# A change to a kernel

A Trainium2 kernel in raw Bass. Each change is traced through the code before it is run; then its result is given, and at the end why.

## The inputs

From the reference program:

~~~python
D_MODEL = 1024
BATCH = 1
SEQ = 512
DEPTH = 1
CHUNK = 64
N_META = 16
N_HEADS = 8
HEAD_DIM = 64
ATTN_WIDTH = N_HEADS * HEAD_DIM
Q_BLOCK = 128
POOL_WINDOWS = (2, 4, 8, 16)
POOL_GROUPS = len(POOL_WINDOWS)
POOL_WIDTH = D_MODEL // 2
POOL_GROUP_DIM = POOL_WIDTH // POOL_GROUPS
N_BRANCHES = 2
Q_OFF = 0
K_OFF = Q_OFF + ATTN_WIDTH
V_OFF = K_OFF + ATTN_WIDTH
F_OFF = V_OFF + ATTN_WIDTH
P_OFF = F_OFF + N_HEADS
G_OFF = P_OFF + POOL_WIDTH
IN_WIDTH = G_OFF + N_BRANCHES * D_MODEL
N_EXPERT_GROUPS = 4
EXPERTS_PER_GROUP = 8
EXPERT_HIDDEN = 256
TOP_K_EXPERTS = 2
RMS_EPS = 1e-6
kernel_name = "hybrid_fox_pool_hiermoe_block"
_drawn_inputs = setup_inputs
def setup_inputs(seed: int = 0) -> dict:
    key = jax.random.key(seed)
    ks = jax.random.split(key, 20)
    f32 = jnp.float32
    D, G, E, F = D_MODEL, N_EXPERT_GROUPS, EXPERTS_PER_GROUP, EXPERT_HIDDEN
    nrm = lambda k, shape, fan_in: jax.random.normal(k, shape, f32) * (fan_in ** -0.5)
    return {
        "x": jax.random.normal(ks[0], (BATCH, SEQ, D), f32),
        "meta_tokens": jax.random.normal(ks[1], (N_META, D), f32),
        "norm_mix_g": 1.0 + 0.05 * jax.random.normal(ks[2], (DEPTH, D), f32),
        "w_in": nrm(ks[3], (DEPTH, D, IN_WIDTH), D),
        "b_forget": jax.random.uniform(ks[4], (DEPTH, N_HEADS), f32, 3.0, 6.0),
        "q_norm_g": 1.0 + 0.05 * jax.random.normal(ks[5], (DEPTH, HEAD_DIM), f32),
        "k_norm_g": 1.0 + 0.05 * jax.random.normal(ks[6], (DEPTH, HEAD_DIM), f32),
        "w_up_attn": nrm(ks[7], (DEPTH, ATTN_WIDTH, D), ATTN_WIDTH),
        "w_pool": nrm(ks[8], (DEPTH, POOL_GROUPS, POOL_GROUP_DIM, POOL_GROUP_DIM), POOL_GROUP_DIM),
        "pool_scale": 1.0 + 0.1 * jax.random.normal(ks[9], (DEPTH, POOL_WIDTH), f32),
        "w_up_pool": nrm(ks[10], (DEPTH, POOL_WIDTH, D), POOL_WIDTH),
        "w_out": nrm(ks[11], (DEPTH, D, D), D),
        "norm_ffn_g": 1.0 + 0.05 * jax.random.normal(ks[12], (DEPTH, D), f32),
        "w_group": nrm(ks[13], (DEPTH, D, G), D),
        "b_group": 0.01 * jax.random.normal(ks[14], (DEPTH, G), f32),
        "w_router": nrm(ks[15], (DEPTH, D, G * E), D),
        "b_router": 0.01 * jax.random.normal(ks[16], (DEPTH, G * E), f32),
        "w1": nrm(ks[17], (DEPTH, G, E, D, F), D),
        "w3": nrm(ks[18], (DEPTH, G, E, D, F), D),
        "w2": nrm(ks[19], (DEPTH, G, E, F, D), F),
    }
def setup_inputs(seed=0):
    import zlib
    import numpy as np
    out = dict(_drawn_inputs(seed))
    spreads = {}
    factors = {'q_norm_g': 3.275, 'k_norm_g': 3.395, 'b_group': 3.49, 'b_router': 4.338}
    for name, (base, spread) in spreads.items():
        noise = np.random.default_rng([zlib.crc32(name.encode()), seed]).standard_normal(out[name].shape)
        drawn = base * np.exp(spread * noise) if base else spread * noise
        out[name] = __import__('jax').numpy.asarray(drawn.astype(out[name].dtype))
    for name, factor in factors.items():
        out[name] = (out[name] * factor).astype(out[name].dtype)
    return out
~~~

## The kernel

This version passes the check below. Parts that the changes do not touch are left out, as marked.

~~~python
import concourse.bass as bass
from concourse import mybir
F32 = mybir.dt.float32
F32R = mybir.dt.float32r
I32 = mybir.dt.int32
U32 = mybir.dt.uint32
ALU = mybir.AluOpType
ACT = mybir.ActivationFunctionType
AX = mybir.AxisListType
P = 128
D = 1024
KD = D // P
SEQ = 512
NT = SEQ // P
META = 16
L = META + SEQ
HEADS, DH = 8, 64
PAIRS = HEADS // 2
AW = HEADS * DH
NG, NE = 4, 8
EXPERTS = NG * NE
F = 256
CAP = 64
BLOCKS = SEQ // CAP
WINDOWS = (2, 4, 8, 16)
EPS = 1e-6
SKIP = 65536.0
Q_OFF, K_OFF, V_OFF = 0, AW, 2 * AW
F_OFF = 3 * AW
P_OFF = F_OFF + HEADS
G_OFF = P_OFF + AW
CP, CV, CK, CQ = range(4)
ORDER = (CK, CQ, CP, CV)
COLUMNS = (P_OFF, V_OFF, K_OFF, Q_OFF)
SLOTS = 4
ROUNDS = EXPERTS // SLOTS
BRANCH_K = (4, 5, 6, 7, 0, 1, 2, 3)
C_ID, C_TRI, C_TRS, C_ONE, C_MASK, C_SLOT = (P * i for i in range(6))
C_I8 = 6 * P
C_VA = C_I8 + NE
C_VB = C_VA + 2 * NT
C_HALF = C_VB + 2 * NT
C_END = C_HALF + 1
NB = len(WINDOWS)
HALF_L = L // 2
def constants():
    import numpy as np
    i = np.arange(P)
    c = np.zeros((P, C_END), np.float32)
    c[:, C_ID:C_ID + P] = i[:, None] == i[None, :]
    c[:, C_TRI:C_TRI + P] = i[:, None] <= i[None, :]
    c[:, C_TRS:C_TRS + P] = i[:, None] < i[None, :]
    c[:, C_ONE:C_ONE + P] = 1
    c[:, C_MASK:C_MASK + P] = np.where(i[None, :] <= i[:, None], 0.0, -1e30)
    c[:, C_SLOT:C_SLOT + P] = i[None, :] % CAP
    c[:, C_I8:C_I8 + NE] = np.arange(NE)
    for t in range(NT):
        for k in range(2):
            c[:, C_VA + 2 * t + k] = 2 * (P * t + i) + 1
            c[:, C_VB + 2 * t + k] = 2 * (P * t + i + SEQ * k) + 1
    c[:, C_HALF] = np.where(i < CAP, -1, 0)
    b = np.zeros((P, 3, NB, P), np.float32)
    for g, w in enumerate(WINDOWS):
        ago = i[None, :] - i[:, None]
        b[:, 0, g] = ((ago >= 0) & (ago < w)) / w - (ago == 0)
        b[:, 1, g] = (ago + P < w) / w
        b[:META, 2, g] = (ago[:META] + META < w) / w
    return {"consts": c, "bands": b.reshape(P, 3 * NB * P)}
class Chain:
    def __init__(self, eng, sem):
        self.eng, self.sem, self.base, self.k = eng, sem, 0, 0
    def __call__(self, ins):
        ins.then_inc(self.sem, 1)
        self.k += 1
        self.eng.wait_ge(self.sem, self.base + self.k)
    def settle(self, base):
        self.base, self.k = base, 0
def program(nc, x, meta_tokens, norm_mix_g, w_in, b_forget, q_norm_g, k_norm_g, w_up_attn, w_pool,
# ... lines 79 to 89 left out
    hn2_rows = nc.dram_tensor("hn2_rows", [2 * SEQ, D // 2], F32).ap()
    y_rows = nc.dram_tensor("y_rows", [4 * SEQ, D // 2], F32).ap()
    nf_rows = nc.dram_tensor("nf_rows", [HEADS, L], F32).ap()
    nf_pairs = nf_rows.rearrange("(q a) s -> q (a s)", a=2)
    BASE = 16512
    KB = 1024
    def sb(name, shape, at, dt=F32):
        return nc.alloc_sbuf_tensor_at(name, shape, dt, offset=BASE + int(at * KB))
    cst = sb("cst", [P, C_END], 0)
    ident = cst[:, C_ID:C_ID + P]
    tri = cst[:, C_TRI:C_TRI + P]
    tri_strict = cst[:, C_TRS:C_TRS + P]
    ones = cst[:, C_ONE:C_ONE + P]
    small = [3.25]
    def keep(name, shape, dt=F32):
        n = 1
        for s in shape[1:]:
            n *= s
        t = sb(name, shape, small[0], dt)
        small[0] += -(-n * 4 // 32) * 32 / KB
        assert small[0] <= 11
        return t
    w_rt = keep("w_rt", [P, KD, NG + EXPERTS])
# ... lines 113 to 159 left out
    QT = sb("QT", [P, SEQ], 31.5)
    KT = sb("KT", [P, L], 33.5)
# ... lines 162 to 184 left out
    hn2T = [sb(f"hn2T{i}", [P, KD, P], at) for i, at in enumerate((148, 152, 106.5, 110.5))]
    junk2 = sb("junk2", [P, 512], 156)
    rt = [114.5]
    def route(name, shape, dt=F32):
        n = 1
        for s in shape[1:]:
            n *= s
        t = sb(name, shape, rt[0], dt)
        rt[0] += -(-n * 4 // 32) * 32 / KB
        assert rt[0] <= 124
        return t
    lg = route("lg", [P, NT, NG + EXPERTS])
# ... lines 197 to 202 left out
    ohg = route("ohg", [P, NT, NG])
    esel = route("esel", [P, NT, NE])
    p2 = route("p2", [P, NT])
    r2 = route("r2", [P, NT])
    gate2 = route("gate2", [P, NT, 2])
    oh8 = route("oh8", [P, NT, 2, NE])
    chosen = route("chosen", [P, NT, EXPERTS])
    rank = route("rank", [P, 2 * NT])
    cmax = route("cmax", [P, 1])
    cmaxi = route("cmaxi", [P, 1], I32)
    skip = route("skip", [P, 2, EXPERTS])
    cand = route("cand", [P, NT * EXPERTS])
    idx = route("idx", [P, 2, EXPERTS], U32)
    gslot = route("gslot", [P, EXPERTS])
    pick = sb("pick", [P, 2 * NT, EXPERTS], 74)
    pickc = sb("pickc", [P, 2 * NT, EXPERTS], 75)
    vals = sb("vals", [P, 2 * NT, 3, EXPERTS], 76)
    rank1 = sb("rank1", [P, 2 * NT, P], 43)
    xg = [sb(f"xg{s}", [P, 512], 11 + 2 * s) for s in range(SLOTS)]
    xT = [sb(f"xT{b}", [P, 512], 19 + 2 * b) for b in range(2)]
    ye = [sb(f"ye{s}", [P, 512], 106.5 + 2 * s) for s in range(SLOTS)]
    hh = [sb(f"hh{b}", [P, P], 23 + b / 2) for b in range(2)]
    hhT = [sb(f"hhT{b}", [P, P], 24 + b / 2) for b in range(2)]
    ex = [sb(f"ex{b}", [P, P], 25 + b / 2) for b in range(2)]
# ... lines 227 to 234 left out
    ps = [nc.alloc_psum_tensor(f"ps{b}", [P, 512], F32) for b in range(8)]
    def sem(name):
        return nc.alloc_semaphore(name)
# ... lines 238 to 284 left out
    sta_hi, sta_lo = sem("sta_hi"), sem("sta_lo")
    g_done, g_ev, g_ok = sem("g_done"), sem("g_ev"), sem("g_ok")
    br_hi, br_lo = sem("br_hi"), sem("br_lo")
    up_done, up_read, mg_hi, mg_lo = sem("up_done"), sem("up_read"), sem("mg_hi"), sem("mg_lo")
    h2_ok = sem("h2_ok")
    hn2_ok, t2_done, t2_ev, lg_done = (sem(n) for n in ("hn2_ok", "t2_done", "t2_ev", "lg_done"))
    ge_in, ge_out, pe_in, pe_out = (sem(n) for n in ("ge_in", "ge_out", "pe_in", "pe_out"))
    ch_ok, before_done, cnt_done, cnt_ok = (sem(n) for n in ("ch_ok", "before_done", "cnt_done", "cnt_ok"))
    tab_in, tab_done, tab_ok = sem("tab_in"), sem("tab_done"), sem("tab_ok")
    xg_zero = sem("xg_zero")
    ga = [sem(f"ga{s}") for s in range(SLOTS)]
    sca = [sem(f"sca{s}") for s in range(SLOTS)]
    t_done, t_ev = sem("t_done"), sem("t_ev")
# ... lines 298 to 303 left out
    def apart(eng):
        eng.sem_inc(passed, 1)
    def bc(ap, shape):
        return ap.to_broadcast(shape)
    N_SMALL = 10
    N_MOV_B = 4 * 4
    N_STA = 2 * KD + KD
    N_RT = NG + EXPERTS
    PAIR_STEPS = 3 * NT + NT
    EXPERT_STEPS = 2
    with nc.Block() as block:
        @block.sync
        def _(sp):
            for i in range(2):
                sp.dma_start(xin[:, i, :], frames[i]).then_inc(ld_x[i], 16)
            sp.dma_start(gain_mix[:, :], norm_mix_g.to_broadcast([P, D])).then_inc(ld_first, 16)
            sp.dma_start(cst[:, :], consts).then_inc(ld_first, 16)
            for i in range(2, NT):
                sp.dma_start(xin[:, i, :], frames[i]).then_inc(ld_x[i], 16)
            sp.dma_start(meta_in[:, :], meta_tokens).then_inc(ld_x[NT], 16)
            sp.wait_ge(wf_zero, 1)
            with nc.allow_non_contiguous_dma(reason="small weights, once"):
# ... lines 326 to 340 left out
                for dst, src in small_loads:
                    sp.dma_start(dst, src).then_inc(ld_small, 16)
            for c in range(1, 4):
                off = COLUMNS[ORDER[c]]
# ... lines 345 to 378 left out
            def load_expert(e, s, used=None):
                if used is not None:
                    sp.wait_ge(up2_done, used)
                sp.dma_start(w13[s][:, 0, :, :], w1e[bass.ds(e, 1)].rearrange("o p h f -> p (o h) f")).then_inc(ld_up[s], 16)
                sp.dma_start(w13[s][:, 1, :, :], w3e[bass.ds(e, 1)].rearrange("o p h f -> p (o h) f")).then_inc(ld_up[s], 16)
                if used is not None:
                    sp.wait_ge(dn_done, used)
                sp.dma_start(w2s[s][:, :, :], w2e[bass.ds(e, 1)].rearrange("o p j d -> p (o j) d")).then_inc(ld_dn[s], 16)
# ... lines 387 to 398 left out
            def load_round(r, e0):
                for s in range(SLOTS):
                    load_expert(sp.snap(r * SLOTS + s, min_val=0, max_val=EXPERTS - 1), s, e0 + (s - SLOTS + 1))
# ... lines 402 to 428 left out
            def pair_v(cols):
                pool.tensor_copy(vN[:, :, :], raw[:, CV, :, cols])
                pool.tensor_copy(vNm[:, :], rawm[:, CV, cols]).then_inc(v_ok, 1)
# ... lines 432 to 446 left out
            def gather(col, s, n, gathers=None, turned=None):
                if gathers is not None:
                    pool.wait_ge(ga[s], gathers)
                    pool.wait_ge(t_done, turned)
                    apart(pool)
                pool.tensor_copy(ixg[s][:, :], idx[:, 0, bass.ds(col, 1)]).then_inc(chain_g, 1)
                pool.wait_ge(chain_g, n)
                apart(pool)
                pool.indirect_dma_start(
                    out=xg[s][:, :], out_offset=None, in_=hn2_rows,
                    in_offset=bass.IndirectOffsetOnAxis(ap=ixg[s][:, 0:1], axis=0),
                    bounds_check=last_row, oob_is_err=False).then_inc(ga[s], 16)
            def scatter(e, col, s, n, scatters=None):
                pool.wait_ge(y_ev, e + 1)
                if scatters is not None:
                    pool.wait_ge(sca[s], scatters)
                apart(pool)
                pool.tensor_copy(ixs[s][:, :], idx[:, 1, bass.ds(col, 1)]).then_inc(chain_g, 1)
                pool.wait_ge(chain_g, n)
                apart(pool)
                pool.indirect_dma_start(
                    out=y_rows, out_offset=bass.IndirectOffsetOnAxis(ap=ixs[s][:, 0:1], axis=0),
                    in_=ye[s][:, :], in_offset=None,
                    bounds_check=last_result, oob_is_err=False).then_inc(sca[s], 16)
            def round_(r, e0, first=False, last=False):
                for s in range(SLOTS):
                    if not last:
                        gather(r * SLOTS + (SLOTS + s), s, e0 * 2 + (SLOTS + 2 * s + 1), e0 * 4 + 16, e0 + (s + 1))
                    scatter(e0 + s, r * SLOTS + s, s, e0 * 2 + (SLOTS + (s + 1 if last else 2 * s + 2)),
                            None if first else e0 * 4)
# ... lines 477 to 502 left out
        def _(act):
            link = Chain(act, chain_a)
            def estimate(dst, src):
                act.activation(dst, src, ACT.Sqrt).then_inc(rs_est, 1)
            def load_table(function):
                link(act.activation(table_out[:, :], table_in[:, :], function))
            def squares(src, dst, sem, linked):
                act.wait_ge(sem, 16)
                n = src.shape[0]
                ins = act.activation(junk[0:n, :], src, ACT.Square, accum_out=dst)
                if linked:
                    link(ins)
                else:
                    ins.then_inc(sq_sum, 1)
# ... lines 517 to 540 left out
            def move_hi(n, src):
                if n >= 2:
                    c, kp = divmod(n - 2, 4)
                    if kp < 3:
                        act.wait_ge(mov_used, 3 * c + kp + 1)
                    else:
                        act.wait_ge(acc_done, NT * (c + 1))
                act.activation(mov[n % 2][0][:, :, :], src, ACT.Copy).then_inc(mov_hi, 1)
            def evacuate(c):
                for i in (0, 2):
                    act.wait_ge(acc_done, NT * c + i + 1)
                    act.activation(raw[:, ORDER[c], i, :], ps[i][:, :], ACT.Copy).then_inc(acc_ev_a, 1)
# ... lines 553 to 583 left out
            act.wait_ge(ld_s[0], 16)
            act.activation(sta[0][0][:, :, :], land_s[0][:, :, 0:P], ACT.Copy).then_inc(sta_hi, 1)
            def exps(n, i):
                w = META + P * (i + 1)
                act.wait_ge(s_read, n)
                for a in range(2):
                    last = act.activation(probs[:, i % 2, a, 0:w], sc[:, a, 0:w], ACT.Exp,
                                          bias=nmx[:, a:a + 1], accum_out=rs[:, i % 2, a:a + 1])
                last.then_inc(e_done, 1)
            act.sem_inc(g_ev, 1)
            def split_hi(p, j):
                b, s = j % 2, j // 2 % 2
                if b == 0:
                    act.wait_ge(ld_s[s], p * 16 + (32 if j == NT else 16))
                act.activation(sta[b][0][:, :, :], land_s[s][:, :, P * b:P * (b + 1)], ACT.Copy).then_inc(sta_hi, 1)
            def gate_out(p, j):
                act.wait_ge(g_done, p * NT + (j + 1))
                act.activation(gates[:, bass.ds(p * NT + j, 1), :].rearrange("p o t -> p (o t)"), ps[0][:, :],
                               ACT.Copy).then_inc(g_ev, 1)
            def turned_out(p, i):
                act.wait_ge(pt_done, p * NT + (i + 1))
                act.activation(pT[:, 0, 0:P * (i + 1)], ps[1][:, 0:P * (i + 1)], ACT.Copy)
                act.activation(pTm[:, :, :].rearrange("p a t -> p (a t)"), ps[6][0:META, 0:2 * P],
                               ACT.Copy).then_inc(pt_ev_a, 1)
            with act.Fori(0, PAIRS) as p:
                split_hi(p, 1)
                act.wait_ge(qk_t, p + 1)
                act.activation(QT[:, :], ps[7][:, :], ACT.Copy, scale=gain_q[:, 0:1]).then_inc(q_ev, 1)
                gate_out(p, 0)
                split_hi(p, 2)
# ... lines 614 to 626 left out
            for k in BRANCH_K:
                if k == BRANCH_K[4]:
                    act.wait_ge(ot_ev, PAIRS)
                act.activation(brT[0][:, k, :], poolT[:, k - 4, :] if k >= 4 else oT[:, k, :], ACT.Copy).then_inc(br_hi, 1)
            for c in range(KD):
                n = 2 * KD + c + 1
                b, s = n % 2, n // 2 % 2
                if n < N_STA:
                    if b == 0:
                        act.wait_ge(ld_s[s], 16 * (PAIRS + 1 + (n - 2 * KD) // 4))
                    if c >= 1:
                        act.wait_ge(up_done, c)
                    act.activation(sta[b][0][:, :, :], land_s[s][:, :, P * b:P * (b + 1)], ACT.Copy).then_inc(sta_hi, 1)
                if c == KD - 1:
                    act.wait_ge(up_done, c)
# ... lines 642 to 645 left out
                act.wait_ge(up_read, c + 1)
                act.activation(mgT[0][:, c, :], mg[c % 2][:, :], ACT.Copy).then_inc(mg_hi, 1)
            act.wait_ge(up_done, KD)
            for c in range(2):
                act.wait_ge(ld_e[c], 16)
                for kp in range(1 - c, 4):
                    move_hi(N_MOV_B + 4 * c + kp, land_e[c][:, 2 * kp:2 * kp + 2, :])
            load_table(ACT.Sqrt)
            for c in range(2):
                for i in range(NT):
                    act.wait_ge(h2_ok, NT * c + i + 1)
                    ins = act.activation(junk2[:, :], h2[:, i, 512 * c:512 * (c + 1)], ACT.Square,
                                         accum_out=ss2[:, c, i:i + 1])
                    if c == 1 and i >= NT - 2:
# ... lines 660 to 662 left out
                            act.wait_ge(var_ok, 6)
                            estimate(rstd[:, 0:NT - 1], nw1[:, 0:NT - 1])
                    else:
                        link(ins)
            act.wait_ge(var_ok, 7)
            estimate(rstd[:, NT - 1:NT], nw1[:, NT - 1:NT])
            for n in range(2 * NT):
                i = n // 2
                if n % 2 == 0:
                    act.wait_ge(hn2_ok, i + 1)
                    act.dma_start(hn2_rows[2 * P * i:2 * P * (i + 1), :].rearrange("(p h) d -> p (h d)", h=2),
                                  hn2[:, i, :]).then_inc(st_hn2, 16)
                act.wait_ge(t2_done, n + 1)
                act.activation(hn2T[i][:, 4 * (n % 2):4 * (n % 2) + 4, :].rearrange("p k t -> p (k t)"),
                               ps[n % 4][:, :], ACT.Copy).then_inc(t2_ev, 1)
            load_table(ACT.Exp)
            act.wait_ge(ge_in, 1)
            act.activation(gex[:, :, :], gex[:, :, :], ACT.Exp).then_inc(ge_out, 1)
            act.wait_ge(pe_in, 1)
            act.activation(p2[:, :], p2[:, :], ACT.Exp).then_inc(pe_out, 1)
            load_table(ACT.Sigmoid)
            def x_ev(e, b):
                act.wait_ge(t_done, e + 1)
                act.activation(xT[b][:, :], ps[b][:, :], ACT.Copy).then_inc(t_ev, 1)
            def sigmoid(e, b):
                act.wait_ge(up2_done, e + 1)
                act.activation(ex[b][:, :], ps[2 + b][:, 0:P], ACT.Sigmoid).then_inc(e2_done, 1)
            def round_(e0, first=False, last=False):
                for s in range(SLOTS):
                    b = s % 2
                    if not (last and s == SLOTS - 1):
                        sigmoid(e0 + (s + 1), 1 - b)
                    if not (last and s >= SLOTS - 2):
                        x_ev(e0 + (s + 2), b)
                    act.wait_ge(dn_done, e0 + (s + 1))
                    if not first:
                        act.wait_ge(sca[s], e0 * 4)
                    act.activation(ye[s][:, :], ps[6 + b][:, :], ACT.Copy).then_inc(y_ev, 1)
            def first_two(e0):
                x_ev(e0, 0)
                sigmoid(e0, 0)
                x_ev(e0 + 1, 1)
# ... lines 705 to 719 left out
        def _(dve):
            link = Chain(dve, chain_v)
            tt, ts, stt = dve.tensor_tensor, dve.tensor_scalar, dve.scalar_tensor_tensor
            def refine(y, v, t):
                link(dve.reciprocal(y, y))
                link(tt(t, y, y, ALU.mult))
                link(tt(t, t, v, ALU.mult))
                link(ts(t, t, -0.5, 1.5, ALU.mult, ALU.add))
                link(tt(y, y, t, ALU.mult))
# ... lines 729 to 731 left out
            for g, cols in enumerate((slice(0, 1), slice(1, NT + 1))):
                dve.wait_ge(sq_sum, g + 1)
                ts(nw1[:, cols], ss[:, cols], 1.0 / D, EPS, ALU.mult, ALU.add).then_inc(var_ok, 1)
                dve.wait_ge(rs_est, g + 1)
                refine(rstd[:, cols], nw1[:, cols], nw3[:, cols])
# ... lines 737 to 742 left out
                if g == 1:
                    dve.wait_ge(wf_h, 1)
                    tt(wf_lo[:, :, :], wf[:, :, :], wf_hi[:, :, :].bitcast(F32), ALU.subtract).then_inc(wf_l, 1)
            for n in range(2 * NT):
                i, half = n // 2, n % 2
# ... lines 748 to 755 left out
            def move_lo(n, src):
                dve.wait_ge(mov_hi, n + 1)
                tt(mov[n % 2][1][:, :, :], src, mov[n % 2][0][:, :, :].bitcast(F32), ALU.subtract).then_inc(mov_lo, 1)
            def evacuate(c):
                for i in (1, 3):
                    dve.wait_ge(acc_done, NT * c + i + 1)
                    dve.tensor_copy(raw[:, ORDER[c], i, :], ps[i][:, :]).then_inc(acc_ev_v, 1)
# ... lines 763 to 823 left out
            def split_lo(p, j):
                b = j % 2
                dve.wait_ge(sta_hi, p * NT + (j + 1))
                tt(sta[b][1][:, :, :], land_s[j // 2 % 2][:, :, P * b:P * (b + 1)],
                   sta[b][0][:, :, :].bitcast(F32), ALU.subtract).then_inc(sta_lo, 1)
            def turned_out(p, i):
                dve.wait_ge(pt_done, p * NT + (i + 1))
                dve.tensor_copy(pT[:, 1, 0:P * (i + 1)], ps[5][:, 0:P * (i + 1)]).then_inc(pt_ev_v, 1)
            def normalise(p, i):
                dve.wait_ge(e_done, p * NT + (i + 1))
                pair(dve.reciprocal(rinv[:, :], rs[:, i % 2, :]))
                for a in range(2):
                    row = probs[:, i % 2, a, 0:META + P * (i + 1)]
                    last = ts(row, row, rinv[:, a:a + 1], None, ALU.mult)
                last.then_inc(pr_ok, 1)
# ... lines 839 to 865 left out
            for n, k in enumerate(BRANCH_K):
                dve.wait_ge(br_hi, n + 1)
                tt(brT[1][:, k, :], poolT[:, k - 4, :] if k >= 4 else oT[:, k, :], brT[0][:, k, :].bitcast(F32),
                   ALU.subtract).then_inc(br_lo, 1)
            for c in range(KD):
                n = 2 * KD + c + 1
                b = n % 2
                if n < N_STA:
                    dve.wait_ge(sta_hi, n + 1)
                    tt(sta[b][1][:, :, :], land_s[n // 2 % 2][:, :, P * b:P * (b + 1)],
                       sta[b][0][:, :, :].bitcast(F32), ALU.subtract).then_inc(sta_lo, 1)
                if c == KD - 1:
                    move_lo(N_MOV_B, land_e[0][:, 0:2, :])
# ... lines 879 to 881 left out
                link(tt(mg2[c % 2][:, :], ps[2 + c % 2][:, :], gates[:, KD + c, :], ALU.mult))
                tt(mg[c % 2][:, :], mg[c % 2][:, :], mg2[c % 2][:, :], ALU.add).then_inc(up_read, 1)
                dve.wait_ge(mg_hi, c + 1)
                tt(mgT[1][:, c, :], mg[c % 2][:, :], mgT[0][:, c, :].bitcast(F32), ALU.subtract).then_inc(mg_lo, 1)
            def residual(c):
                for i in range(NT):
                    dve.wait_ge(acc_done, (4 + c) * NT + i + 1)
                    half = h2[:, i, 512 * c:512 * (c + 1)]
                    tt(half, half, ps[(4, 0)[c] + i][:, :], ALU.add).then_inc(h2_ok, 1)
            for c in range(2):
                for kp in range(1 - c, 4):
                    move_lo(N_MOV_B + 4 * c + kp, land_e[c][:, 2 * kp:2 * kp + 2, :])
                    if kp == 0 and c == 1:
                        dve.wait_ge(ld_h2, 16 * NT)
                        residual(0)
            residual(1)
            def norm_rows(i):
                stt(hn2[:, i, :], h2[:, i, :], rstd[:, i:i + 1], gain_ffn[:, :], ALU.mult, ALU.mult).then_inc(hn2_ok, 1)
            dve.wait_ge(ld_gf, 16)
            for g, cols in enumerate((slice(0, NT - 1), slice(NT - 1, NT))):
                dve.wait_ge(sq_sum, 5 + g)
                link(tt(ss[:, cols], ss2[:, 0, cols], ss2[:, 1, cols], ALU.add))
                ts(nw1[:, cols], ss[:, cols], 1.0 / D, EPS, ALU.mult, ALU.add).then_inc(var_ok, 1)
                dve.wait_ge(rs_est, 4 + g)
                refine(rstd[:, cols], nw1[:, cols], nw3[:, cols])
                if g == 0:
                    norm_rows(0)
            for i in range(1, NT):
                norm_rows(i)
            link(dve.memset(gl8[:, :, :], -3e38))
            dve.wait_ge(lg_done, NT)
            link(tt(lg[:, :, :], ps[4][:, 0:NT * N_RT].rearrange("p (i n) -> p i n", i=NT),
                    bc(bias_rt[:, :].unsqueeze(1), [P, NT, N_RT]), ALU.add))
            link(dve.tensor_copy(gl8[:, :, 0:NG], lg[:, :, 0:NG]))
            def top8(src):
                for i in range(NT):
                    last = dve.max(top[:, i, :], src[:, i, :])
                link(last)
                for i in range(NT):
                    last = dve.max_index(topi[:, i, :], top[:, i, :], src[:, i, :])
                link(last)
            top8(gl8)
            tt(gex[:, :, :], lg[:, :, 0:NG], bc(top[:, :, 0:1], [P, NT, NG]), ALU.subtract).then_inc(ge_in, 1)
            link(dve.tensor_copy(idf[:, :, 0:1], topi[:, :, 0:1]))
            link(tt(ohg[:, :, :], bc(cst[:, C_I8:C_I8 + NG].unsqueeze(1), [P, NT, NG]), bc(idf[:, :, 0:1], [P, NT, NG]),
# ... lines 927 to 931 left out
            top8(esel)
            tt(p2[:, :], top[:, :, 1], top[:, :, 0], ALU.subtract).then_inc(pe_in, 1)
            link(dve.tensor_copy(idf[:, :, :], topi[:, :, 0:2]))
            link(tt(oh8[:, :, :, :], bc(cst[:, C_I8:C_I8 + NE].unsqueeze(1).unsqueeze(1), [P, NT, 2, NE]),
# ... lines 936 to 941 left out
            pki = pick[:, :, :].rearrange("p (i k) e -> p i k e", k=2)
            tt(chosen[:, :, :], pki[:, :, 0, :], pki[:, :, 1, :], ALU.add).then_inc(ch_ok, 1)
            dve.wait_ge(ge_out, 1)
            link(dve.reduce_sum(gtop[:, :], gex[:, :, :], axis=AX.X))
            dve.wait_ge(pe_out, 1)
            link(ts(r2[:, :], p2[:, :], 1.0, None, ALU.add))
            link(tt(r2[:, :], r2[:, :], gtop[:, :], ALU.mult))
            link(dve.reciprocal(gate2[:, :, 0], r2[:, :]))
            link(tt(gate2[:, :, 1], gate2[:, :, 0], p2[:, :], ALU.mult))
            for v, val in enumerate((cst[:, C_VA:C_VA + 2 * NT], cst[:, C_VB:C_VB + 2 * NT],
                                     gate2[:, :, :].rearrange("p i k -> p (i k)"))):
                last = tt(vals[:, :, v, :], pick[:, :, :], bc(val.unsqueeze(2), [P, 2 * NT, EXPERTS]), ALU.mult)
            link(last)
            dve.wait_ge(before_done, 1)
            before = ps[5][:, 0:NT * EXPERTS].rearrange("p (i e) -> p i e", i=NT)
            pci = pickc[:, :, :].rearrange("p (i k) e -> p i k e", k=2)
            for k in range(2):
                last = tt(pci[:, :, k, :], pki[:, :, k, :], before, ALU.mult)
            link(last)
            link(dve.reduce_sum(rank[:, :], pickc[:, :, :], axis=AX.X))
            def make_tables(n, step):
                for h in range(2):
                    ik = slice(NT * h, NT * (h + 1))
                    tt(rank1[:, ik, :], bc(cst[:, C_SLOT:C_SLOT + P].unsqueeze(1), [P, NT, P]),
                       bc(rank[:, ik].unsqueeze(2), [P, NT, P]), ALU.is_equal).then_inc(tab_in, 1)
                dve.wait_ge(tab_done, n)
                tab = ps[7][:, 0:2 * EXPERTS]
                flat = skip[:, :, :].rearrange("p v e -> p (v e)")
                step(ts(flat, tab, 0.0, SKIP, ALU.is_equal, ALU.mult))
                dve.tensor_copy(gslot[:, :], ps[7][:, 2 * EXPERTS:3 * EXPERTS])
                stt(idx[:, :, :].rearrange("p v e -> p (v e)"), tab, cst[:, C_HALF:C_HALF + 1], flat,
                    ALU.add, ALU.add).then_inc(tab_ok, 1)
            make_tables(1, link)
            dve.wait_ge(cnt_done, 1)
            link(dve.reduce_max(cmax[:, :], ps[6][:, 0:EXPERTS], axis=AX.X))
            dve.tensor_copy(cmaxi[:, :], cmax[:, :]).then_inc(cnt_ok, 1)
# ... lines 978 to 980 left out
            def round_(r, e0):
                turn.settle(e0 * EXPERT_STEPS)
                for s in range(SLOTS):
                    b = s % 2
                    turn(dve.tensor_copy(gcol[b][:, :], gslot[:, bass.ds(r * SLOTS + s, 1)]))
                    dve.wait_ge(e2_done, e0 + (s + 1))
                    turn(stt(hh[b][:, :], ps[2 + b][:, 0:P], gcol[b][:, 0:1], ex[b][:, :], ALU.mult, ALU.mult))
                    tt(hh[b][:, :], hh[b][:, :], ps[2 + b][:, P:2 * P], ALU.mult).then_inc(hh_ok, 1)
                    dve.wait_ge(ht_done, e0 + (s + 1))
                    dve.tensor_copy(hhT[b][:, :], ps[4 + b][:, 0:P]).then_inc(ht_ev, 1)
                assert turn.k == EXPERT_STEPS * SLOTS
            with dve.Fori(0, ROUNDS) as r:
                round_(r, r * SLOTS)
            dve.wait_ge(cnt_ok, 1)
            fullest = dve.value_load(cmaxi[0:1, 0:1], min_val=0, max_val=SEQ)
            fill = Chain(dve, chain_t)
            with dve.If(fullest > CAP):
                with dve.Fori(1, BLOCKS) as blk:
                    with dve.If(fullest > blk * CAP):
                        fill.settle(blk * 2 - 2)
                        fill(ts(rank[:, :], rank[:, :], float(-CAP), None, ALU.add))
                        for s in range(SLOTS):
                            dve.wait_ge(sca[s], blk * (16 * ROUNDS))
                        make_tables(blk + 1, fill)
                        dve.wait_ge(tab_ok, blk + 1)
                        apart(dve)
                        with dve.Fori(0, ROUNDS) as r:
                            round_(r, blk * EXPERTS + r * SLOTS)
            for i in range(NT):
                dve.wait_ge(ld_y[i], 32)
                link(tt(h2[:, i, :], h2[:, i, :], yfin[:, i, 0, :], ALU.add))
                tt(h2[:, i, :], h2[:, i, :], yfin[:, i, 1, :], ALU.add).then_inc(yf_ok, 1)
        @block.tensor
        def _(pe):
            mm, tp = pe.matmul, pe.transpose
            def split_mm(dst, held, moved, first, final):
                for n, (u, v) in enumerate(((0, 0), (0, 1), (1, 0))):
                    last = mm(dst, held[u], moved[v], start=first and n == 0, stop=final and n == 2)
                return last
# ... lines 1020 to 1042 left out
            last.then_inc(f_done, 1)
            def accumulate(n0, held, bank0, before=None, ready=None):
                for kp in range(4):
                    pe.wait_ge(mov_lo, n0 + (kp + 1))
                    steps = [(k2, i) for k2 in range(2) for i in range(NT)]
                    for k2, i in steps if kp < 3 else sorted(steps, key=lambda step: step[1]):
                        k = 2 * kp + k2
                        if ready is not None and i == 0:
                            ready(k)
                        if k == 0 and before is not None:
                            before(i)
                        last = split_mm(ps[bank0 + i][:, :],
                                        [h[:, k, held[1] + P * i:held[1] + P * (i + 1)] for h in held[0]],
                                        [mov[kp % 2][n][:, k2, :] for n in range(2)], k == 0, k == KD - 1)
                        if k == KD - 1:
                            last.then_inc(acc_done, 1)
                    if kp < 3:
                        last.then_inc(mov_used, 1)
# ... lines 1061 to 1069 left out
                def freed(i):
                    if i % 2 == 0:
                        pe.wait_ge(acc_ev_a, c * 2 + (i // 2 - 1))
                    else:
                        pe.wait_ge(acc_ev_v, c * 2 + (i // 2 - 1))
# ... lines 1075 to 1102 left out
            def raw_scores(i, a, c0, c1, dst):
                rows = slice(DH * a, DH * (a + 1))
                return mm(dst, QT[rows, P * i:P * (i + 1)], KT[rows, c0:c1], start=True, stop=True)
            def tile_scores(i):
                w = META + P * (i + 1)
                m = min(w, 512)
                for a in range(2):
                    last = raw_scores(i, a, 0, m, ps[2 + a][:, 0:m])
                if w > m:
                    raw_scores(i, 0, m, w, ps[4][:, META:2 * META]).then_inc(s_last, 1)
                else:
                    last.then_inc(s_done, 1)
            def turn_probs(i):
                for a in range(2):
                    for j in range(i + 1):
                        tp(ps[(1, 5)[a]][:, P * j:P * (j + 1)],
                           probs[:, i % 2, a, META + P * j:META + P * (j + 1)], ident)
                for a in range(2):
                    last = tp(ps[6][0:META, P * a:P * (a + 1)], probs[:, i % 2, a, 0:META], ident)
                last.then_inc(pt_done, 1)
            def gate_work(p, u0, n):
                for u in range(u0, u0 + n):
                    j, k = divmod(u, KD)
                    if k == 0:
                        pe.wait_ge(sta_lo, p * NT + (j + 1))
                        pe.wait_ge(g_ev, p * NT + (j + 1))
                    last = split_mm(ps[0][:, :], [sta[j % 2][m][:, k, :] for m in range(2)],
                                    [h[:, k, META:L] for h in hnT], k == 0, k == KD - 1)
                    if k == KD - 1:
                        last.then_inc(g_done, 1)
                return u0 + n
            AFTER_TURN, AFTER_PV = (4, 3, 2, 2), (1, 2, 6, 0)
# ... lines 1135 to 1169 left out
            def up(c0, first):
                for b in range(2):
                    pe.wait_ge(sta_lo, c0 + (2 * KD + b + 1))
                    if not first:
                        pe.wait_ge(up_read, c0 + (b - 1))
                    for n, k in enumerate(BRANCH_K):
                        if first and b == 0:
                            pe.wait_ge(br_lo, n + 1)
                        last = split_mm(ps[2 * (k // 4) + b][:, :], [sta[b][m][:, k, :] for m in range(2)],
                                        [h[:, k, :] for h in brT], k % 4 == 0, k % 4 == 3)
                    last.then_inc(up_done, 1)
            up(0, True)
            with pe.Fori(1, KD // 2) as q:
                up(q * 2, False)
            accumulate(N_MOV_B, (mgT, 0), 4, ready=lambda k: pe.wait_ge(mg_lo, k + 1))
            accumulate(N_MOV_B + 4, (mgT, 0), 0)
            def logits(i):
                pe.wait_ge(t2_ev, 2 * i + 2)
                for k in range(KD):
                    last = mm(ps[4][:, N_RT * i:N_RT * (i + 1)], hn2T[i][:, k, :], w_rt[:, k, :],
                              start=k == 0, stop=k == KD - 1)
                last.then_inc(lg_done, 1)
            for i in range(NT):
                pe.wait_ge(hn2_ok, i + 1)
                for half in range(2):
                    n = 2 * i + half
                    if n >= 4:
                        pe.wait_ge(t2_ev, n - 3)
                    for j in range(4):
                        k = 4 * half + j
                        last = tp(ps[n % 4][:, P * j:P * (j + 1)], hn2[:, i, P * k:P * (k + 1)], ident)
                    last.then_inc(t2_done, 1)
                if i:
                    logits(i - 1)
            logits(NT - 1)
            pe.wait_ge(ch_ok, 1)
            before = ps[5][:, 0:NT * EXPERTS].rearrange("p (i e) -> p i e", i=NT)
            mm(before, tri_strict, chosen[:, :, :], start=True, stop=False)
            for j in range(NT - 1):
                last = mm(before[:, j + 1:NT, :], ones, bc(chosen[:, j:j + 1, :], [P, NT - 1 - j, EXPERTS]),
                          start=False, stop=j == NT - 2)
            last.then_inc(before_done, 1)
            for i in range(NT):
                last = mm(ps[6][:, 0:EXPERTS], ones, chosen[:, i, :], start=i == 0, stop=i == NT - 1)
            last.then_inc(cnt_done, 1)
            def table(n):
                for ik in range(2 * NT):
                    if ik % NT == 0:
                        pe.wait_ge(tab_in, n * 2 + (1 + ik // NT))
                    last = mm(ps[7][:, 0:3 * EXPERTS], rank1[:, ik, :],
                              vals[:, ik, :, :].rearrange("p v e -> p (v e)"), start=ik == 0, stop=ik == 2 * NT - 1)
                last.then_inc(tab_done, 1)
            table(0)
            def turn_rows(s, b, gathers):
                pe.wait_ge(ga[s], gathers)
                xr = xg[s][:, :].rearrange("p (q c) -> p c q", c=4)
                for c in range(4):
                    last = tp(ps[b][:, P * c:P * (c + 1)], xr[:, c, :], ident)
                last.then_inc(t_done, 1)
            def loaded(s, r16):
                return 16 if s == SLOTS else r16 if s == 0 and not (isinstance(r16, int) and r16 == 0) else r16 + 16
            def up_products(s, b, e, r16):
                pe.wait_ge(t_ev, e + 1)
                pe.wait_ge(ld_up[s], loaded(s, r16) * 2)
                for c in range(4):
                    for h in range(2):
                        held = xT[b][:, P * c + CAP * h:P * c + CAP * (h + 1)]
                        for fh in range(2):
                            k = F * c + P * fh
                            last = mm(ps[2 + b][CAP * fh:CAP * (fh + 1), 0:2 * P].rearrange("p (w f) -> p w f", w=2),
                                      held, w13[s][:, :, h, k:k + P],
                                      start=c == 0 and h == 0, stop=c == 3 and h == 1)
                last.then_inc(up2_done, 1)
            def round_(r16, e0, first=False, last_round=False, slot0=0):
                for s in range(SLOTS):
                    b = s % 2
# ... lines 1246 to 1272 left out
            with pe.If(fullest > CAP):
                with pe.Fori(1, BLOCKS) as blk:
                    with pe.If(fullest > blk * CAP):
                        pe.wait_ge(y_ev, blk * EXPERTS)
                        table(blk)
                        r16 = blk * (16 * ROUNDS)
# ... lines 1279 to 1284 left out
_INS = ["x", "meta_tokens", "norm_mix_g", "w_in", "b_forget", "q_norm_g", "k_norm_g", "w_up_attn", "w_pool",
        "pool_scale", "w_up_pool", "w_out", "norm_ffn_g", "w_group", "b_group", "w_router", "b_router", "w1", "w3", "w2"]
def kernel(**inputs):
# ... lines 1288 to 1294 left out
    for name, a in given.items():
        arrays[f"in_{name}"] = a
        args.append(nc.dram_tensor(f"in_{name}", a.shape, mybir.dt.from_np(a.dtype), kind="ExternalInput").ap())
    args.append(nc.dram_tensor("out_0", (1, SEQ, D), F32, kind="ExternalOutput").ap())
# ... lines 1299 to 1302 left out
~~~

## The check

Each version is built for the chip and then run in the instruction-level simulator with its race detector on. The run must end, and the outputs must be finite and agree with the reference within bounds. A version can fail by a data race, a semaphore race, a deadlock, NaN or inf, wrong values, a read of memory that it has not written, or a refusal by the build. The simulator fills memory that was never written with NaN and refuses most reads of bytes that still belong to an earlier tile.

## Change 1, to the kernel above

~~~diff
--- before.py
+++ after.py
@@ -40,7 +40,8 @@
 C_VA = C_I8 + NE
 C_VB = C_VA + 2 * NT
 C_HALF = C_VB + 2 * NT
-C_END = C_HALF + 1
+C_FOLD = C_HALF + 1
+C_END = C_FOLD + NG + EXPERTS
 NB = len(WINDOWS)
 HALF_L = L // 2
 def constants():
@@ -59,6 +60,7 @@
             c[:, C_VA + 2 * t + k] = 2 * (P * t + i) + 1
             c[:, C_VB + 2 * t + k] = 2 * (P * t + i + SEQ * k) + 1
     c[:, C_HALF] = np.where(i < CAP, -1, 0)
+    c[:, C_FOLD:C_END] = i[:, None] % (P // 2) == np.arange(NG + EXPERTS)[None, :]
     b = np.zeros((P, 3, NB, P), np.float32)
     for g, w in enumerate(WINDOWS):
         ago = i[None, :] - i[:, None]
@@ -100,7 +102,8 @@
     tri = cst[:, C_TRI:C_TRI + P]
     tri_strict = cst[:, C_TRS:C_TRS + P]
     ones = cst[:, C_ONE:C_ONE + P]
-    small = [3.25]
+    fold = cst[:, C_FOLD:C_END]
+    small = [3.4375]
     def keep(name, shape, dt=F32):
         n = 1
         for s in shape[1:]:
@@ -206,7 +209,7 @@
     r2 = route("r2", [P, NT])
     gate2 = route("gate2", [P, NT, 2])
     oh8 = route("oh8", [P, NT, 2, NE])
-    chosen = route("chosen", [P, NT, EXPERTS])
+    chosen = route("chosen", [P, NT, EXPERTS], F32R)
     rank = route("rank", [P, 2 * NT])
     cmax = route("cmax", [P, 1])
     cmaxi = route("cmaxi", [P, 1], I32)
@@ -216,8 +219,12 @@
     gslot = route("gslot", [P, EXPERTS])
     pick = sb("pick", [P, 2 * NT, EXPERTS], 74)
     pickc = sb("pickc", [P, 2 * NT, EXPERTS], 75)
-    vals = sb("vals", [P, 2 * NT, 3, EXPERTS], 76)
-    rank1 = sb("rank1", [P, 2 * NT, P], 43)
+    vals = sb("vals", [P, 2 * NT, 4, EXPERTS], 76, F32R)
+    wide = sb("wide", [P, 2 * NT, EXPERTS], 80)
+    rank1 = sb("rank1", [P, 2 * NT, P], 43, F32R)
+    tri_r = sb("tri_r", [P, P], 47, F32R)
+    ones_r = sb("ones_r", [P, P], 47.5, F32R)
+    lgT = sb("lgT", [P, SEQ], 48)
     xg = [sb(f"xg{s}", [P, 512], 11 + 2 * s) for s in range(SLOTS)]
     xT = [sb(f"xT{b}", [P, 512], 19 + 2 * b) for b in range(2)]
     ye = [sb(f"ye{s}", [P, 512], 106.5 + 2 * s) for s in range(SLOTS)]
@@ -288,6 +295,7 @@
     up_done, up_read, mg_hi, mg_lo = sem("up_done"), sem("up_read"), sem("mg_hi"), sem("mg_lo")
     h2_ok = sem("h2_ok")
     hn2_ok, t2_done, t2_ev, lg_done = (sem(n) for n in ("hn2_ok", "t2_done", "t2_ev", "lg_done"))
+    flat_ok, lgT_zero, lg_ev, folded = (sem(n) for n in ("flat_ok", "lgT_zero", "lg_ev", "folded"))
     ge_in, ge_out, pe_in, pe_out = (sem(n) for n in ("ge_in", "ge_out", "pe_in", "pe_out"))
     ch_ok, before_done, cnt_done, cnt_ok = (sem(n) for n in ("ch_ok", "before_done", "cnt_done", "cnt_ok"))
     tab_in, tab_done, tab_ok = sem("tab_in"), sem("tab_done"), sem("tab_ok")
@@ -650,6 +658,8 @@
                 act.wait_ge(ld_e[c], 16)
                 for kp in range(1 - c, 4):
                     move_hi(N_MOV_B + 4 * c + kp, land_e[c][:, 2 * kp:2 * kp + 2, :])
+            act.activation(tri_r[:, :], tri_strict, ACT.Copy)
+            act.activation(ones_r[:, :], ones, ACT.Copy).then_inc(flat_ok, 1)
             load_table(ACT.Sqrt)
             for c in range(2):
                 for i in range(NT):
@@ -666,6 +676,13 @@
                         link(ins)
             act.wait_ge(var_ok, 7)
             estimate(rstd[:, NT - 1:NT], nw1[:, NT - 1:NT])
+            def logits_out(i):
+                act.wait_ge(lg_done, i + 1)
+                act.wait_ge(lgT_zero, 1)
+                for h in range(2):
+                    rows, cols = slice(P // 2 * h, P // 2 * h + N_RT), slice(P * i, P * (i + 1))
+                    last = act.activation(lgT[rows, cols], ps[4 + 2 * (i % 2)][rows, 0:P], ACT.Copy)
+                last.then_inc(lg_ev, 1)
             for n in range(2 * NT):
                 i = n // 2
                 if n % 2 == 0:
@@ -675,6 +692,9 @@
                 act.wait_ge(t2_done, n + 1)
                 act.activation(hn2T[i][:, 4 * (n % 2):4 * (n % 2) + 4, :].rearrange("p k t -> p (k t)"),
                                ps[n % 4][:, :], ACT.Copy).then_inc(t2_ev, 1)
+                if n % 2 == 1 and i > 0:
+                    logits_out(i - 1)
+            logits_out(NT - 1)
             load_table(ACT.Exp)
             act.wait_ge(ge_in, 1)
             act.activation(gex[:, :, :], gex[:, :, :], ACT.Exp).then_inc(ge_out, 1)
@@ -895,6 +915,7 @@
                         dve.wait_ge(ld_h2, 16 * NT)
                         residual(0)
             residual(1)
+            dve.memset(lgT[:, :], 0.0).then_inc(lgT_zero, 1)
             def norm_rows(i):
                 stt(hn2[:, i, :], h2[:, i, :], rstd[:, i:i + 1], gain_ffn[:, :], ALU.mult, ALU.mult).then_inc(hn2_ok, 1)
             dve.wait_ge(ld_gf, 16)
@@ -909,8 +930,8 @@
             for i in range(1, NT):
                 norm_rows(i)
             link(dve.memset(gl8[:, :, :], -3e38))
-            dve.wait_ge(lg_done, NT)
-            link(tt(lg[:, :, :], ps[4][:, 0:NT * N_RT].rearrange("p (i n) -> p i n", i=NT),
+            dve.wait_ge(folded, 1)
+            link(tt(lg[:, :, :], ps[5][:, 0:NT * N_RT].rearrange("p (i n) -> p i n", i=NT),
                     bc(bias_rt[:, :].unsqueeze(1), [P, NT, N_RT]), ALU.add))
             link(dve.tensor_copy(gl8[:, :, 0:NG], lg[:, :, 0:NG]))
             def top8(src):
@@ -948,12 +969,14 @@
             link(tt(r2[:, :], r2[:, :], gtop[:, :], ALU.mult))
             link(dve.reciprocal(gate2[:, :, 0], r2[:, :]))
             link(tt(gate2[:, :, 1], gate2[:, :, 0], p2[:, :], ALU.mult))
-            for v, val in enumerate((cst[:, C_VA:C_VA + 2 * NT], cst[:, C_VB:C_VB + 2 * NT],
-                                     gate2[:, :, :].rearrange("p i k -> p (i k)"))):
-                last = tt(vals[:, :, v, :], pick[:, :, :], bc(val.unsqueeze(2), [P, 2 * NT, EXPERTS]), ALU.mult)
+            for dst, val in ((vals[:, :, 0, :], cst[:, C_VA:C_VA + 2 * NT]), (vals[:, :, 1, :], cst[:, C_VB:C_VB + 2 * NT]),
+                             (wide[:, :, :], gate2[:, :, :].rearrange("p i k -> p (i k)"))):
+                last = tt(dst, pick[:, :, :], bc(val.unsqueeze(2), [P, 2 * NT, EXPERTS]), ALU.mult)
             link(last)
+            link(dve.tensor_copy(vals[:, :, 2, :], wide[:, :, :]))
+            link(tt(vals[:, :, 3, :], wide[:, :, :], vals[:, :, 2, :].bitcast(F32), ALU.subtract))
             dve.wait_ge(before_done, 1)
-            before = ps[5][:, 0:NT * EXPERTS].rearrange("p (i e) -> p i e", i=NT)
+            before = ps[0][:, 0:NT * EXPERTS].rearrange("p (i e) -> p i e", i=NT)
             pci = pickc[:, :, :].rearrange("p (i k) e -> p i k e", k=2)
             for k in range(2):
                 last = tt(pci[:, :, k, :], pki[:, :, k, :], before, ALU.mult)
@@ -968,7 +991,8 @@
                 tab = ps[7][:, 0:2 * EXPERTS]
                 flat = skip[:, :, :].rearrange("p v e -> p (v e)")
                 step(ts(flat, tab, 0.0, SKIP, ALU.is_equal, ALU.mult))
-                dve.tensor_copy(gslot[:, :], ps[7][:, 2 * EXPERTS:3 * EXPERTS])
+                step(dve.tensor_copy(gslot[:, :], ps[7][:, 2 * EXPERTS:3 * EXPERTS]))
+                tt(gslot[:, :], gslot[:, :], ps[7][:, 3 * EXPERTS:4 * EXPERTS], ALU.add)
                 stt(idx[:, :, :].rearrange("p v e -> p (v e)"), tab, cst[:, C_HALF:C_HALF + 1], flat,
                     ALU.add, ALU.add).then_inc(tab_ok, 1)
             make_tables(1, link)
@@ -997,7 +1021,7 @@
             with dve.If(fullest > CAP):
                 with dve.Fori(1, BLOCKS) as blk:
                     with dve.If(fullest > blk * CAP):
-                        fill.settle(blk * 2 - 2)
+                        fill.settle(blk * 3 - 3)
                         fill(ts(rank[:, :], rank[:, :], float(-CAP), None, ALU.add))
                         for s in range(SLOTS):
                             dve.wait_ge(sca[s], blk * (16 * ROUNDS))
@@ -1185,9 +1209,12 @@
             accumulate(N_MOV_B + 4, (mgT, 0), 0)
             def logits(i):
                 pe.wait_ge(t2_ev, 2 * i + 2)
+                if i >= 2:
+                    pe.wait_ge(lg_ev, i - 1)
                 for k in range(KD):
-                    last = mm(ps[4][:, N_RT * i:N_RT * (i + 1)], hn2T[i][:, k, :], w_rt[:, k, :],
-                              start=k == 0, stop=k == KD - 1)
+                    h = P // 2 * (k % 2)
+                    last = mm(ps[4 + 2 * (i % 2)][h:h + N_RT, 0:P], w_rt[:, k, :], hn2T[i][:, k, :],
+                              start=k < 2, stop=k >= KD - 2)
                 last.then_inc(lg_done, 1)
             for i in range(NT):
                 pe.wait_ge(hn2_ok, i + 1)
@@ -1202,21 +1229,26 @@
                 if i:
                     logits(i - 1)
             logits(NT - 1)
+            for i in range(NT):
+                pe.wait_ge(lg_ev, i + 1)
+                last = mm(ps[5][:, N_RT * i:N_RT * (i + 1)], lgT[:, P * i:P * (i + 1)], fold, start=True, stop=True)
+            last.then_inc(folded, 1)
+            pe.wait_ge(flat_ok, 1)
             pe.wait_ge(ch_ok, 1)
-            before = ps[5][:, 0:NT * EXPERTS].rearrange("p (i e) -> p i e", i=NT)
-            mm(before, tri_strict, chosen[:, :, :], start=True, stop=False)
+            before = ps[0][:, 0:NT * EXPERTS].rearrange("p (i e) -> p i e", i=NT)
+            mm(before, tri_r[:, :], chosen[:, :, :], start=True, stop=False)
             for j in range(NT - 1):
-                last = mm(before[:, j + 1:NT, :], ones, bc(chosen[:, j:j + 1, :], [P, NT - 1 - j, EXPERTS]),
+                last = mm(before[:, j + 1:NT, :], ones_r[:, :], bc(chosen[:, j:j + 1, :], [P, NT - 1 - j, EXPERTS]),
                           start=False, stop=j == NT - 2)
             last.then_inc(before_done, 1)
             for i in range(NT):
-                last = mm(ps[6][:, 0:EXPERTS], ones, chosen[:, i, :], start=i == 0, stop=i == NT - 1)
+                last = mm(ps[6][:, 0:EXPERTS], ones_r[:, :], chosen[:, i, :], start=i == 0, stop=i == NT - 1)
             last.then_inc(cnt_done, 1)
             def table(n):
                 for ik in range(2 * NT):
                     if ik % NT == 0:
                         pe.wait_ge(tab_in, n * 2 + (1 + ik // NT))
-                    last = mm(ps[7][:, 0:3 * EXPERTS], rank1[:, ik, :],
+                    last = mm(ps[7][:, 0:4 * EXPERTS], rank1[:, ik, :],
                               vals[:, ik, :, :].rearrange("p v e -> p (v e)"), start=ik == 0, stop=ik == 2 * NT - 1)
                 last.then_inc(tab_done, 1)
             table(0)
~~~

### Trace

1. Hunks in order.
- `constants`: 36 `C_FOLD` columns are appended, so `C_END` goes from 793 to 829. `small` starts at 3.4375.
- Buffers: `chosen`, `vals` and `rank1` become F32R, and `vals` gains a fourth plane. New are `wide` (80), `tri_r` (47), `ones_r` (47.5) and `lgT` (48).
- Semaphores: `flat_ok`, `lgT_zero`, `lg_ev`, `folded`.
- ACT: two copies into `tri_r` and `ones_r`, and `logits_out`.
- DVE: `memset` of `lgT`, `lg` read from `ps[5]`, `before` read from `ps[0]`, `vals` planes 2 and 3, `gslot` built in two steps, `fill.settle(blk * 3 - 3)`.
- PE: `logits` turned round into banks 4 and 6, four fold products into `ps[5]`, flat products in F32R, table width 128.

2. Space. `cst` is now 829 × 4 = 3316 B, below 3.4375 KB = 3520 B. `small` grows by 192 B under `assert small[0] <= 11`; the other `keep` calls are partly left out, so that total cannot be formed. `vals` is 8 × 4 × 32 × 4 = 4096 B, 76 to 80. `wide` is 1024 B, 80 to 81. `rank1` is 43 to 47, `tri_r` 47 to 47.5, `ones_r` 47.5 to 48, `lgT` 2048 B, 48 to 50. They do not overlap one another, `hn2T`, `ye` or `route`. The allocations of lines 162 to 184 and 227 to 234 are left out, so overlap with weights or `mgT` is not decided by printed lines.

3. Shapes of the turned logits. `mm(ps[..][h:h + N_RT, 0:P], w_rt[:, k, :], hn2T[i][:, k, :])` has held [128, 36], moving [128, 128] and output [36, 128], which agree. The output starts at partition 0 or 64. The Trainium skill (TensorE) wants the output's start partition at 0, 32, 64 or 96 as the column tile, and both values satisfy that.

4. Do two open groups in one bank clear each other? k=0 starts at h=0 and k=1 starts at h=64. The Trainium skill's PSUM page says a start clears the bank over only the 32-partition quadrants written. M=36 covers quadrants 0 and 1, then 2 and 3. The k=1 start leaves the first group's bits standing. k=2 to 7 add, and k=6 and 7 stop. Each half holds its own four terms.

5. Fold. ACT copies rows 0:36 and 64:100 into `lgT`. Rows 36:64 and 100:128 would be unwritten but for `dve.memset(lgT[:, :], 0.0).then_inc(lgT_zero, 1)`. ACT waits on `lgT_zero` before its first copy, so zeroing cannot land on top of data, and PE inherits that order through `lg_ev`. `fold[p, n]` is 1 where p % 64 == n, so output [token, n] is row n plus row 64+n. All operands are F32, so only summation order changes. The zero rows meet zero columns of `fold`, without NaN.

6. Handshake by hand. PE does transposes n=0..3, then `logits(0)` needs `t2_ev` 2. ACT evacuates n=0..3, then `logits_out(0)` waits `lg_done` 1, which `logits(0)` gives. PE then does n=4, 5 (needs `t2_ev` 1, 2) and `logits(1)` needs `t2_ev` 4, already given. ACT does n=4, 5 and `logits_out(1)`. PE does n=6, 7 (needs 3, 4), `logits(2)` needs `t2_ev` 6 and `lg_ev` 1. ACT does n=6, 7, `logits_out(2)`. `logits(3)` needs `t2_ev` 8 and `lg_ev` 2; `logits_out(3)` follows. No cycle appears.

7. Banks during that stage. While ACT reads bank 4 for i=0, PE writes bank 6 for i=1; i=2 returns to bank 4 only after `lg_ev` 1, and i=3 to bank 6 after `lg_ev` 2. Banks 4 to 7 were last read by `residual(0)`, which precedes `hn2_ok` in the DVE's in-order queue. The four folds write `ps[5]` in disjoint columns, each a complete group, so clearing bits harms no finished data. DVE reads it only after `folded`.

8. `before` in `ps[0]`. Its last reader is ACT's evacuation n=4; PE has waited `t2_ev` 8 and `lg_ev` 4. Could `turn_rows` write `ps[0]` before DVE reads `before`? DVE links the `pci` products and the rank reduction, then increments `tab_in`; `table(0)` waits for it ahead of any turning of rows. That orders it. The count in `ps[6]` follows `lg_ev` 4, after ACT's last read of bank 6. Meanwhile DVE may still read `ps[5]`, but nothing on PE writes it there.

9. F32R values. `tri_r` and `ones_r` are written by ACT, and `flat_ok` sits on the second copy; ACT is FIFO and PE waits `flat_ok` 1. They hold 0 and 1. `chosen` and `rank1` hold 0 and 1. `vals` plane 1 reaches 2 × 1023 + 1 = 2047, eleven bits, and plane 0 only 1023; the kernel's own hi/lo splits suggest F32R keeps about that much or more, though the Trainium skill does not say its width. Each slot matches at most one token, so the table carries single values. If 2047 needed more bits than F32R keeps, indices would go wrong; this is a residual risk. The gate goes as plane 2 (rounded) plus plane 3 (`wide` minus plane 2), so precision is restored. Both links are waited for before `rank1` and `tab_in`. Every product has both sides F32R, and the moving widths 128, 96, 64 and 32 are all within a bank.

10. `make_tables`. `step(dve.tensor_copy(gslot...))` is waited for before `tt(gslot, gslot, ps[7][:, 96:128])`, so the read-after-write is guarded. Only one tensor input lies in PSUM. The following `stt` carries `tab_ok`, and round copies of `gslot` come after `link(reduce_max)` in the first pass or after the `tab_ok` wait in the block pass; completion of a later DVE instruction covers the earlier `tt`.

11. Is the fill count right? Each block does one `fill` for `rank`, then two `step` calls: 3. Block 1 has base 0 and waits 1, 2, 3; block 2 has base 3 and waits 4, 5, 6; block 7 has base 18 and ends at 21. `blk * 3 - 3` matches. The round chain `turn` is created in left-out lines and its steps do not change.

12. Timing of `tri_r`. ACT writes 47 to 48 after `up_done` 8 while the output accumulation may still run on PE. A buffer such as `mgT` there would be a race, but its address is unseen. `lgT` is zeroed only after `residual(1)`, when all accumulation has ended. ACT's read of `tri_strict` and `ones` follows the constant load through PE work whose opening lines are partly left out.

13. Weighing. No fault follows from printed lines. The riskiest new access is PE's read of the whole of `lgT`, closed by `act.wait_ge(lgT_zero, 1)` together with `pe.wait_ge(lg_ev, i + 1)`. What remains open is the total of `small`, unseen neighbours at 47 to 50 and 79 to 81 and the width of F32R. The forecast is a pass.

Verdict before the run: it passes the check (chance of passing: 82 in 100).

### Result

The version passed the check.

## Why change 1 passed

A near version failed with a data race:

~~~text
PsumBankConflict: PSUM bank conflict (core 0): Activation READ(ps4) and the earlier PE WRITE(ps4) both use PSUM bank 4, partitions 0-31, and nothing orders them: the earlier instruction is PE instruction #1641 and engine Activation is only synchronized with PE instructions through #1628.
Prior Instruction I-3598 :  PE Matmult out=[dt.float32@ps4_set+128:[[512, 36], [1, 128]]] in=[dt.float32@hn2T1_138_set+512:[[1024, 128], [1, 128]], dt.float32@w_rt_50_set+144:[[288, 128], [1, 36]]] start_tensor_calc=False stop_tensor_calc=False tile_size=(128, 64) tile_position=(0, 0) 
[cut]
~~~

From that version to this one:

~~~diff
--- before.py
+++ after.py
@@ -682,5 +682,5 @@
                 for h in range(2):
                     rows, cols = slice(P // 2 * h, P // 2 * h + N_RT), slice(P * i, P * (i + 1))
-                    last = act.activation(lgT[rows, cols], ps[4][rows, cols], ACT.Copy)
+                    last = act.activation(lgT[rows, cols], ps[4 + 2 * (i % 2)][rows, 0:P], ACT.Copy)
                 last.then_inc(lg_ev, 1)
             for n in range(2 * NT):
@@ -1210,7 +1210,9 @@
             def logits(i):
                 pe.wait_ge(t2_ev, 2 * i + 2)
+                if i >= 2:
+                    pe.wait_ge(lg_ev, i - 1)
                 for k in range(KD):
                     h = P // 2 * (k % 2)
-                    last = mm(ps[4][h:h + N_RT, P * i:P * (i + 1)], w_rt[:, k, :], hn2T[i][:, k, :],
+                    last = mm(ps[4 + 2 * (i % 2)][h:h + N_RT, 0:P], w_rt[:, k, :], hn2T[i][:, k, :],
                               start=k < 2, stop=k >= KD - 2)
                 last.then_inc(lg_done, 1)
~~~

The turned logits could most easily have broken on a PSUM bank shared by PE and ACT. PE writes one tile's logits while ACT copies out the tile before.

In this version `ps[4 + 2 * (i % 2)]` puts tiles 0 and 2 in bank 4 and tiles 1 and 3 in bank 6. `pe.wait_ge(lg_ev, i - 1)` holds tile 2 until ACT has copied tile 0, and tile 3 until it has copied tile 1. `act.wait_ge(lg_done, i + 1)` orders each copy after its own products.

The near version kept every tile in `ps[4]`, in columns `P * i:P * (i + 1)`, with no `lg_ev` wait in `logits`. Its message names a PE Matmult into `ps4` at element offset 128, reading `hn2T1`: that is tile 1. The Activation read of `ps4` was synchronized with PE only through #1628, while the write was #1641. The read is likely the copy of tile 0; the message is cut before naming it.

The columns were disjoint, but the rule goes by bank and partitions. The message says so ("both use PSUM bank 4, partitions 0-31"), and the Trainium skill's PSUM page says the same per bank and 32-partition quadrant, disjoint columns included.

The trace in hindsight. The forecast was right. Step 7 decided it: alternating banks plus the `lg_ev` wait before reuse, which is where the near version failed. Step 6 counted the same waits and found no cycle.

Two details of the trace are wrong, and neither changes the forecast. The last sentence of step 8 says DVE may still read `ps[5]` during the count; it cannot, because PE has waited for `ch_ok`, which DVE raises only after its linked read of `ps[5]` into `lg`. Step 5 says the zero rows of `lgT` meet zero columns of `fold`; they meet its zero rows, 36:64 and 100:128, since the product sums over the partition. The other steps hold.

Steps 2 and 12 rested on left-out allocations at 47 to 50 and 79 to 81, and step 9 on a guess about F32R's width. The pass settles these for the simulator: no race and no read of an earlier tile's bytes was reported, and slot values up to 2047 came out well enough for the check. How the chip rounds F32R is not run. Step 13 named PE's read of the whole of `lgT` as the riskiest access; the near version shows that the shared bank was at least as delicate.

To carry over. When matmul output is evacuated by another engine tile by tile, check that the next tile's write goes to another bank, or other 32-partition quadrants, or waits for the evacuation, or that the evacuation waits for that write. Disjoint columns of one bank do not separate the two engines.
